# A change to a kernel

A Trainium2 kernel in raw Bass. Each change is traced through the code before it is run; then its result is given, and at the end why.

## The inputs

From the reference program:

~~~python
D_MODEL = 1024
BATCH = 1
SEQ = 512
DEPTH = 1
CHUNK = 64
QBLK = 128
A_QBLK = CHUNK
HEAD_DIM = 64
A_HEADS = 8
A_DIM = A_HEADS * HEAD_DIM
IDX_HEADS = 8
IDX_DIM = 64
TOPK_MAX = 256
B_HEADS = 8
B_DIM = B_HEADS * HEAD_DIM
C_HEADS = 4
C_HEAD_DIM = 128
C_DIM = C_HEADS * C_HEAD_DIM
N_MEM = 256
N_BRANCH = 3
D_FF = ((8 * D_MODEL // 3 + 255) // 256) * 256
REL_BUCKETS = 32
REL_MAX_DIST = 128
EPS = 1e-6
SPLIT_SIZES = (A_DIM, A_DIM, A_DIM, IDX_HEADS * IDX_DIM, IDX_DIM, IDX_HEADS,
               B_DIM, B_DIM, B_DIM, C_DIM, N_BRANCH * D_MODEL)
N_IN = sum(SPLIT_SIZES)
DEPTH_2 = 2
N_A = DEPTH_2 // 2
N_B = DEPTH_2 - N_A
PLE_DIM = 256
ROPE_THETA = 10000.0
A_HEADS_2 = 4
A_DQK = 128
A_DV = 256
A_QK = A_HEADS_2 * A_DQK
A_VW = A_HEADS_2 * A_DV
A_CONV = 4
A_CHUNK = 64
A_COLS = 2 * A_QK + 3 * A_VW + 2 * A_HEADS_2
B_KV_HEADS = 4
B_HD = 128
DILATED_GROUPS = ((128, 1), (512, 4), (2048, 16))
B_GROUPS = len(DILATED_GROUPS)
B_QW = B_GROUPS * B_KV_HEADS * B_HD
def setup_inputs(seed=0):
    out = dict(first_inputs(seed))
    for name, value in second_inputs(seed + 1).items():
        if name != "x":
            out[name + "_2"] = value
    return out
def setup_inputs(seed=0):
    import zlib
    import numpy as np
    out = dict(_drawn_inputs(seed))
    spreads = {}
    factors = {'b_gate': 8.0,
     'g_mem': 8.0,
     'g_mix_post': 3.319,
     'g_ffn_pre': 3.147,
     'g_ffn_post': 4.719,
     'hnorm_a_2': 3.598,
     'norm_kv_2': 8.0,
     'knorm_2': 8.0,
     'norm_b_2': 8.0,
     'qnorm_b_2': 8.0,
     'ple_norm_2': 7.307}
    for name, (base, spread) in spreads.items():
        noise = np.random.default_rng([zlib.crc32(name.encode()), seed]).standard_normal(out[name].shape)
        drawn = base * np.exp(spread * noise) if base else spread * noise
        out[name] = __import__('jax').numpy.asarray(drawn.astype(out[name].dtype))
    for name, factor in factors.items():
        out[name] = (out[name] * factor).astype(out[name].dtype)
    return out
~~~

## The kernel

This version passes the check below. Parts that the changes do not touch are left out, as marked.

~~~python
from contextlib import ExitStack
import math
import numpy as np
import concourse.bass as bass
from concourse import mybir
F32 = mybir.dt.float32
F32R = mybir.dt.float32r
ALU = mybir.AluOpType
ACT = mybir.ActivationFunctionType
AX_X = mybir.AxisListType.X
ds = bass.ds
P = 128
S = 512
NT = S // P
D = 1024
KD = D // P
SLAB = 2048
HALF = 512
# ... lines 19 to 30 left out
STAGES = [("mk", 2), ("mv", 2), ("cq", 2), ("ik", 1), ("iq", 2), ("aqk", 4), ("av", 2), ("bqk", 4),
# ... lines 32 to 37 left out
BASE, EV_A, EV_V, COUNT = {}, {}, {}, dict(STAGES)
# ... lines 39 to 41 left out
        BASE[name], EV_A[name], EV_V[name] = g, a, v
# ... lines 43 to 62 left out
        first = 2 * (BASE[SEAMS[name]] % 2)
# ... lines 64 to 109 left out
LAG_T, LAG_OUT = 3, 4
# ... lines 111 to 113 left out
IK_W = 72
# ... lines 115 to 127 left out
def at(base, i, o, unroll=2):
    return base + o + unroll * i, (base + o) % 2, (base + o) // 2 + unroll // 2 * i
def over_slabs(eng, stage, body, first=0, count=None, unroll=2):
# ... lines 131 to 142 left out
def _program(nc, A, ctx):
    SB0 = 16512
    ARENA = 115
    def place(name, kib, words, dtype=F32, parts=P):
        return nc.alloc_sbuf_tensor_at(name, [parts, words], dtype, offset=SB0 + int(kib * 1024))
    def arena(name, kib, words, dtype=F32, parts=P):
        return place(name, ARENA + kib, words, dtype, parts)
    def sem(name):
        return ctx.enter_context(nc.semaphore(name))
# ... lines 152 to 156 left out
    h_hi = place("h_hi", 64, KD * S, F32R)
    h_lo = place("h_lo", 80, KD * S, F32R)
# ... lines 159 to 161 left out
    gain_row = place("gain_row", 108.5, D)
    col = place("col", 112.5, V_ROWS)
    SMALL = [113.0]
    def small(name, words):
        t = place(name, SMALL[0], words)
# ... lines 167 to 199 left out
    mkT, mv = arena("mkT", 64, 4 * N_MEM), arena("mv", 68, 2 * HALF)
# ... lines 201 to 205 left out
    yb_hi, yb_lo = arena("yb_hi", 16, 4 * S, F32R), arena("yb_lo", 24, 4 * S, F32R)
    bv = arena("bv", 64, NT * HALF)
    stick_a = [arena(f"stick_a{n}", k, PACK) for n, k in enumerate((72, 82, 48, 53))]
    sp_raw, sp_hi, sp_lo = arena("sp_raw", 77, PACK), arena("sp_hi", 87, PACK, F32R), arena("sp_lo", 58, PACK, F32R)
    sums_r = place("sums_r", 103.5, 2 * P, F32R)
    aqkT = arena("aqkT", 32, 8 * S)
    ya_hi, ya_lo = arena("ya_hi", 32, 4 * S, F32R), arena("ya_lo", 40, 4 * S, F32R)
    av = arena("av", 58, NT * HALF)
    onehot = arena("onehot", 54, SPAN, parts=BUCKETS)
    rel_sb = arena("rel_sb", 57, 8, parts=BUCKETS)
    bias_row = arena("bias_row", 60, SPAN, parts=8)
    bias = arena("bias", 66, 8 * S)
# ... lines 218 to 223 stand in the diff
    rows_out = arena("rows_out", 0, ROW)
    f_hi, f_lo = arena("f_hi", 0, NF * S, F32R), arena("f_lo", 44, NF * S, F32R)
    ff_sig, ff_prod = arena("ff_sig", 88, S), arena("ff_prod", 90, S)
    y_hi, y_lo = [ya_hi, yb_hi, yc_hi], [ya_lo, yb_lo, yc_lo]
    qk2T = arena("qk2T", 0, KD * S)
    V1W = 257
# ... lines 230 to 233 left out
    decay = [arena("decay0", 65, PACK), place("decay1", 99.5, PACK)]
    wts = [arena("wts0", 70, PACK), place("wts1", 85, PACK)]
    rows4 = [arena(n, 75 + 2 * i, S, parts=4) for i, n in enumerate(["i_row", "f_row", "nf_row", "a_row", "m_row", "em_row"])]
    i_row, f_row, nf_row, a_row, m_row, em_row = rows4
    m_all = [arena(f"m_all{h}", 75 + 2 * h, S) for h in range(3)] + [place("m_all3", 106.5, S)]
    y2_hi, y2_lo = arena("y2_hi", 0, KD * S, F32R), arena("y2_lo", 65, KD * S, F32R)
    ple_proj, ple_gate = arena("ple_proj", 33, ROW), arena("ple_gate", 49, ROW)
    p_rows = place("p_rows", 64, NT * 256)
    pT_hi, pT_lo = place("pT_hi", 68, 2 * S, F32R), place("pT_lo", 72, 2 * S, F32R)
    hk_hi, hk_lo = arena("hk_hi", 0, KD * S, F32R), arena("hk_lo", 16, KD * S, F32R)
    xs_b = arena("xs_b", 48, ROW)
    k3, v3 = arena("k3", 40, NT * HALF), arena("v3", 32, NT * HALF)
    k3T, z3T = arena("k3T", 24, 4 * S), arena("z3T", 40, 4 * S)
    q3 = [arena(f"q3{g}", 48 + 8 * g, NT * HALF) for g in range(3)]
    q3T = arena("q3T", 0, 12 * S)
    rope_gc, rope_gs = arena("rope_gc", 72, NT * P), arena("rope_gs", 74, NT * P)
    rope_u = [arena("rope_u0", 76, HALF), arena("rope_u1", 82, HALF)]
    rope_sq = arena("rope_sq", 84, NT * HALF)
# ... lines 252 to 254 left out
    prob3T = [place(f"prob3T{a}", 80 + 2 * a, S) for a in range(2)]
    prob_y = place("prob_y", 84, S)
    y3_hi, y3_lo = place("y3_hi", 64, 4 * S, F32R), place("y3_lo", 72, 4 * S, F32R)
    banks = ctx.enter_context(nc.psum_tensor("banks", [P, 8, 512], F32))
# ... lines 259 to 261 left out
    ld_vec, ld_const, ld_ident, ld_vec0 = sem("ld_vec"), sem("ld_const"), sem("ld_identity"), sem("ld_first_vec")
    first_rows, first_half_hi = sem("first_rows_loaded"), sem("first_halves_hi")
    root_diag_made, root_row, mk_scaled = sem("root_diagonal_made"), sem("root_row_made"), sem("mk_scaled")
    ld_x, ld_mem = [sem("ld_x0"), sem("ld_x1")], [sem("ld_mem0"), sem("ld_mem1")]
    ld_onehot, bias_out, ld_bias, ld_gain, ld_p = (sem(n) for n in ("ld_onehot", "bias_out", "ld_bias", "ld_gain", "ld_p"))
    ld_gates, ld_late = sem("ld_gates"), sem("ld_late")
    row_out, row_in = sem("stabiliser_row_out"), sem("stabiliser_rows_in")
    slab_in = [sem("slab_in0"), sem("slab_in1")]
    hi_made, lo_made, slab_used = sem("hi_made"), sem("lo_made"), sem("slab_used")
    ev_a, ev_v = sem("emptied_by_scalar"), sem("emptied_by_vector")
    raw_init = sem("raw_init")
    t_done, t_hi, t_lo = sem("transposed"), sem("transposed_hi"), sem("transposed_lo")
    n_sq, n_ms, n_rs, n_xs = sem("norm_sumsq"), sem("norm_meansq"), sem("norm_rstd"), sem("norm_scaled")
    n_xs_act = sem("norm_scaled_by_act")
    r_tile, r_cols, tile_done = sem("resid_tile_updated"), sem("resid_cols_updated"), sem("whole_tile_done")
    chain_v, chain_a = sem("vector_chain"), sem("scalar_chain")
    col_made, bias_mm, bias_row_made = sem("col_made"), sem("bias_mm"), sem("bias_row_made")
    x_mm, x_relu, x_acc = sem("index_mm"), sem("index_relu"), sem("index_acc")
    at_log, at_neg, at_exp, at_norm = sem("logits"), sem("logits_negated"), sem("exponents"), sem("probs")
    at_tr, at_trc, at_out, at_hi, at_lo = (sem(n) for n in ("probs_T", "probs_T_copied", "attn_out", "attn_hi", "attn_lo"))
    selected = sem("selected")
# ... lines 283 to 288 stand in the diff
    merge_step, ffn_step = sem("merge_step"), sem("ffn_step")
    lo_merged, lo_ffn, cv_mul = sem("merged_lo_made"), sem("ffn_lo_made"), sem("conv_first_silu")
    iw_T, iw_made = sem("index_weights_T"), sem("index_weights")
    m_abs, m_rows, m_colT, m_cols = (sem(n) for n in ("gate_rows_ln", "gate_rows", "gate_cols_T", "gate_cols"))
    m_s, m_e, m_em, m_w, m_out, m_h, m_ss, m_ms, m_rs, m_y = (sem(n) for n in (
        "mlstm_s", "mlstm_decay", "mlstm_masked", "mlstm_w", "mlstm_out", "mlstm_h", "mlstm_ss", "mlstm_ms", "mlstm_rs", "mlstm_y"))
    v1_ones = sem("v1_ones")
    rp_pow = sem("rope_k_pow")
    rp_sq, rp_ms, rp_rs, rp_done, rp_T, rp_Tc = (sem(n) for n in (
        "rope_squares", "rope_ms", "rope_rs", "rope_done", "rope_T", "rope_T_copied"))
    w_sum = sem("window_sums")
    iq_lo = sem("first_index_query_lo")
    seam_lo, rows_made = sem("seam_slab_lo_piece"), sem("projected_rows_gained")
    first_lo = sem("first_slabs_lo")
    out_done = sem("out_done")
    def slot_of(tensor, slot, words=SLAB):
        return tensor[:, slot * SLAB:slot * SLAB + words]
    def wait_tile(eng, stage, t, c=0):
        if t < NT - 1:
            eng.wait_ge(tile_done, (NT - 1) * (GROUP_NO[stage] + c) + t + 1)
        else:
            eng.wait_ge(slab_used, BASE[stage] + COUNT[stage] // GROUPS[stage] * (c + 1))
# ... lines 311 to 322 left out
    def _(sp):
        first = slot_of(raw, 0).rearrange("p (k c) -> p k c", k=KD)
# ... lines 325 to 332 left out
        def load(stage, pieces, first=0, count=None, unroll=2):
            def body(i, s, j):
                g, slot, _ = at(BASE[stage], i, s, unroll)
                if BASE[stage] + s >= 2:
                    sp.wait_ge(lo_made, g - 1)
                for dst, src in pieces(slot, s, j):
                    sp.dma_start(dst, src).then_inc(slab_in[slot], 16)
            over_slabs(sp, stage, body, first, count, unroll)
        def columns(w, c0, rows=D, width=256):
            kt = rows // P
            def pieces(slot, s, j):
                dst = slot_of(raw, slot, kt * width).rearrange("p (k c) -> p k c", k=kt)
# ... lines 345 to 347 left out
        def load_wide(stage, w):
            per = COUNT[stage] // WIDE[stage]
            for s in range(COUNT[stage]):
                g = BASE[stage] + s
                c, row = s // per, s % per * HALF
                dst = slot_of(raw, g % 2).rearrange("p (k c) -> p k c", k=4)
                sp.wait_ge(lo_made, g - 1)
# ... lines 355 to 361 left out
        def index_pieces(slot, s, j):
            dst = slot_of(raw, slot, KD * IK_W).rearrange("p (k c) -> p k c", k=KD)
# ... lines 364 to 381 left out
        with sp.Fori(0, KD // 2) as i:
            for s in range(6):
                g, slot, _ = at(BASE["gate"], i, s, 6)
                branch, col0 = s % 3, (2 * i + s // 3) * P
                up = A[("w_up_a", "w_up_b", "w_up_c")[branch]]
                sp.wait_ge(lo_made, g - 1)
                sp.dma_start(slot_of(raw, slot, KD * P).rearrange("p (k c) -> p k c", k=KD),
                             w_in[:, ds(C_GATE + branch * D + col0, P)].rearrange("(k p) c -> p k c", p=P)).then_inc(slab_in[slot], 16)
# ... lines 390 to 392 left out
        def ffn_pieces(slot, s, j):
            dst = slot_of(raw, slot).rearrange("p (b k c) -> p b k c", b=2, k=KD)
# ... lines 395 to 397 left out
        def gate_pieces(slot, s, j):
            dst = slot_of(raw, slot, KD * P).rearrange("p (k c) -> p k c", k=KD)
# ... lines 400 to 421 left out
    def _(pool):
# ... lines 423 to 562 left out
        for step in range(16):
# ... lines 564 to 577 left out
    def _(pe):
        def mm(out, lhsT, rhs, start, stop, **kw):
            return pe.matmul(out, lhsT, rhs, start=start, stop=stop, **kw)
        def mm3(out, l_hi, l_lo, r_hi, r_lo, start, stop):
            mm(out, l_hi, r_hi, start, False)
            mm(out, l_hi, r_lo, False, False)
            return mm(out, l_lo, r_hi, False, stop)
# ... lines 585 to 606 left out
        def wait_slab(stage, i, s, j, unroll=2, whole=True):
            g, slot, _ = at(BASE[stage], i, s, unroll)
            for ev, table, share in ((ev_a, EV_A, 0), (ev_v, EV_V, 1)):
                if stage in WHOLE or SHARES.get(stage, (1, 1))[share] == 0:
                    pe.wait_ge(ev, table[stage])
                elif BASE[stage] + s >= 2:
                    pe.wait_ge(ev, table[stage] + j - 1)
            if whole:
                pe.wait_ge(lo_made, g + 1)
            return slot
# ... lines 617 to 642 left out
        def gemm_T(stage, x_hi, x_lo, kt=KD, tok=S, first=0, count=None, after=None, whole=True):
            def body(i, s, j, ready=None):
                slot = wait_slab(stage, i, s, j, whole=whole or ready is None)
                hi = slot_of(w_hi, slot).rearrange("p (k c) -> p k c", k=kt)
                lo = slot_of(w_lo, slot).rearrange("p (k c) -> p k c", k=kt)
# ... lines 648 to 655 left out
        def gemm_wide(stage, c, x_hi, x_lo, half, kt=KD, ready=None, bank_free=None, between=None, after_tile=None):
            per = kt // 4
            for s in range(per):
                g = BASE[stage] + per * c + s
                pe.wait_ge(lo_made, g + 1)
                hi, lo = (slot_of(w, g % 2).rearrange("p (k c) -> p k c", k=4) for w in (w_hi, w_lo))
# ... lines 662 to 679 left out
        def gemm_rows(stage, x_hi, x_lo, kt=KD, tok=S, width=256, first=0, count=None, after=None, between=None, whole=True, begun=0):
            def body(i, s, j, ready=None):
                slot = wait_slab(stage, i, s, j, whole=whole or ready is None)
                hi = slot_of(w_hi, slot, kt * width).rearrange("p (k c) -> p k c", k=kt)
                lo = slot_of(w_lo, slot, kt * width).rearrange("p (k c) -> p k c", k=kt)
# ... lines 685 to 739 left out
        def products_beside(beside, step):
            for stage, s, b, k in in_step(beside, step):
# ... lines 742 to 747 left out
                if in_pieces and b == 0 and k == 6:
                    pe.wait_ge(lo_made, BASE["iq"] + 1)
                hi, lo = (slot_of(w, slot).rearrange("p (k c) -> p k c", k=KD) for w in (w_hi, w_lo))
                ins = mm3(banks[:, 2 * slot + b, :], hi[:, k, b * P:(b + 1) * P], lo[:, k, b * P:(b + 1) * P],
                          h_hi[:, k * S:(k + 1) * S], h_lo[:, k * S:(k + 1) * S], k == 0, k == KD - 1)
                if (b, k) == (1, KD - 1):
                    ins.then_inc(slab_used, 1)
        slot = wait_slab("ik", 0, 0, 0)
        hi, lo = (slot_of(w, slot, KD * IK_W).rearrange("p (k c) -> p k c", k=KD) for w in (w_hi, w_lo))
# ... lines 757 to 759 left out
        ins.then_inc(slab_used, 1)
        pe.wait_ge(t_lo, TR["ffnA"])
        pe.wait_ge(ev_a, EV_A["ik"])
        pe.wait_ge(ev_v, EV_V["ik"])
        U_C, U_A, U_D = 0, 16, 48
        for step in range(16 + LAG_OUT):
# ... lines 766 to 784 left out
            if step == 1:
                pe.wait_ge(ev_v, EV_V["ik"] + 1)
# ... lines 787 to 789 left out
            for j, pair, t in score_pairs(step):
                pe.wait_ge(ev_a, EV_A["iq"] + 1 + pair // 2)
                pe.wait_ge(ev_v, EV_V["iq"] + 1 + pair // 2)
                if j:
                    pe.wait_ge(x_relu, 2 * j)
                for b in range(2):
                    rows = slice(64 * b, 64 * b + 64)
                    mm(banks[:, score_bank(j) + b, 0:(t + 1) * P], iqT[rows, pair * S + t * P:pair * S + (t + 1) * P],
# ... lines 798 to 802 left out
        gemm_T("aqk", h_hi, h_lo, first=1, count=3)
        gemm_rows("av", h_hi, h_lo)
        def pair_logits(n):
            pe.wait_ge(at_neg, U_A + n)
            for m in (n, n + 1):
# ... lines 808 to 810 left out
                mm(banks[:, 4 + m % 2, 0:w], aqkT[rows, (h // 2) * S + t * P:(h // 2) * S + (t + 1) * P],
                   aqkT[rows, (4 + h // 2) * S:(4 + h // 2) * S + w], True, True).then_inc(at_log, 1)
        def pair_outputs(n):
            pe.wait_ge(at_trc, U_A + n + 2)
            if n == 0:
                pe.wait_ge(ev_a, EV_A["bqk"])
                pe.wait_ge(ev_v, EV_V["bqk"])
            pair, t = n // 8, n % 8 // 2
            if t == 0:
                pe.wait_ge(at_lo, 4 + pair)
            for kt in range(t + 1):
                for b in range(2):
                    h = 2 * pair + b
                    ins = mm(banks[64 * b:64 * b + 64, 7, t * P:(t + 1) * P], av[:, kt * HALF + h * 64:kt * HALF + (h + 1) * 64],
# ... lines 825 to 827 left out
        def first_rows_of_bv(k0, k1):
            slot = wait_slab("bv", 0, 0, 0)
            hi, lo = (slot_of(w, slot).rearrange("p (k c) -> p k c", k=KD) for w in (w_hi, w_lo))
            for k in range(k0, k1):
                mm3(banks[:, 2 * slot, 0:256], h_hi[:, k * S:k * S + P], h_lo[:, k * S:k * S + P], hi[:, k, :], lo[:, k, :], k == 0, k == KD - 1)
        for step in range(32 + LAG_OUT):
            if step < 32 and step % 2 == 0:
                pair_logits(step)
            if step >= 33:
                first_rows_of_bv(*((0, 3), (3, 6), (6, 8))[step - 33])
            if 0 <= step - LAG_T < 32:
                u = U_A + step - LAG_T
                attn_transposes(u, prob[u % 4], head_and_tile(u - U_A)[1] + 1)
            if step > LAG_OUT and step % 2 == 1:
                pair_outputs(step - LAG_OUT - 1)
# ... lines 843 to 862 stand in the diff
            rows = slice(64 * (h % 2), 64 * (h % 2) + 64)
            for kt in tiles:
                ins = mm(stick_tiles(h)[kt], bqkT[rows, (4 + h // 2) * S + kt * P:(4 + h // 2) * S + (kt + 1) * P],
                         bqkT[rows, (h // 2) * S + kt * P:(h // 2 + 1) * S], kt != 3, False, skip_group_check=True)
            ins.then_inc(st_z, 1)
        def stick_sums(h, part, pairs):
            for jt, kt in pairs:
                off = (kt - jt) * P
                ins = mm(stick_tiles(h)[jt][:, off:], sums_r[:, 0:P] if jt == kt else sums_r[:, P:2 * P],
                         part[:, TILE_AT[kt]:TILE_AT[kt] + TILE_N[kt]], False, part is sp_lo and kt == NT - 1, skip_group_check=True)
# ... lines 873 to 884 stand in the diff
            pe.wait_ge(at_lo, 8)
            pe.wait_ge(ev_a, EV_A["bv"] + 1)
            pe.wait_ge(ev_v, EV_V["bv"] + 1)
            stick_z_mm(0, (1, 3, 2))
# ... lines 889 to 895 stand in the diff
                        pe.wait_ge(st_a, 2 * (step - 2) + n + 1)
                    stick_z_mm(step, tiles)
            if step == 3:
                pe.wait_ge(ev_a, EV_A["gate"])
                pe.wait_ge(ev_v, EV_V["gate"])
            if step >= 3 and step % 2 == 1:
                stick_pair((step - 3) // 2)
# ... lines 903 to 910 stand in the diff
                pe.wait_ge(st_sp, 2 * h + 1)
# ... lines 912 to 929 stand in the diff
                gate_slab(i, s)
        def gemm_whole(stage, x_hi, x_lo, ready=None, ahead_of_last=None):
            n = COUNT[stage]
            turns = [(s, [(q, t) for q in range(2) for t in range(NT)] if s else [(q, t) for p in (2, 0) for q in range(2) for t in (p, p + 1)])
                     for s in range(n - 2)]
            last = ((n - 2, (0, 1, 2)), (n - 1, (0, 1)), (n - 2, (3,)), (n - 1, (2, 3))) if n > 1 else ((0, range(NT)),)
            for s, tiles in last:
                turns.append((s, [(q, t) for t in tiles for q in range(2)]))
            for s, products in turns:
                slot = (BASE[stage] + s) % 2
                pe.wait_ge(lo_made, BASE[stage] + s + 1)
                hi, lo = (slot_of(w, slot).rearrange("p (q d) -> p q d", q=2) for w in (w_hi, w_lo))
                for q, t in products:
                    k = 2 * s + q
                    if ready is not None and t == (0 if s else 2):
# ... lines 945 to 947 left out
                    if n == 1 and q == 0:
                        pe.wait_ge(ev_v, EV_V[stage] - 6 + 2 * t)
                    elif s == 0 and (q, t) == (0, 0):
                        wait_emptied(EV_A[stage], EV_V[stage])
                    at_ = slice(k * S + t * P, k * S + (t + 1) * P)
                    for half in range(2):
                        c = slice(half * 512, half * 512 + 512)
                        ins = mm3(banks[:, 2 * t + half, :], x_hi[:, at_], x_lo[:, at_], hi[:, q, c], lo[:, q, c],
# ... lines 956 to 958 left out
                if s == 0 or t == NT - 1:
                    ins.then_inc(slab_used, 1)
        def pieces_in(stage, s, first_piece, at_products):
            def ready(b, k):
                if (b, k) in at_products:
# ... lines 964 to 966 left out
                    else:
                        pe.wait_ge(lo_made, BASE[stage] + s + 1)
            return ready
        def by_halves(name, slabs):
            for half, t0 in (("A", 0), ("B", 2)):
# ... lines 972 to 975 left out
                for n, (bank, blocks, weights_of, made) in enumerate(slabs):
                    for b, k in [(b, k) for k0 in (0, 4) for b in range(blocks) for k in range(k0, k0 + 4)]:
# ... lines 978 to 984 left out
                        ins = mm3(banks[:, bank + b, c], weights_of(w_hi, b, k), weights_of(w_lo, b, k), h_hi[:, at_], h_lo[:, at_],
                                  k == 0, k == KD - 1)
                    if half == "B":
                        ins.then_inc(slab_used, 1)
        gemm_whole("wout", merged_hi, merged_lo, lambda k: pe.wait_ge(lo_merged, k + 1))
        def ffn_weights(slot):
            return lambda w, b, k: slot_of(w, slot).rearrange("p (b k c) -> p b k c", b=2, k=KD)[:, b, k]
        def body_ffn(i, s, j, ready=None):
            slot = wait_slab("ffn_in", i, s, j, whole=ready is None)
            for b in range(2):
                hi, lo = (slot_of(w, slot).rearrange("p (b k c) -> p b k c", b=2, k=KD) for w in (w_hi, w_lo))
# ... lines 996 to 1000 left out
            ins.then_inc(slab_used, 1)
# ... lines 1002 to 1016 left out
        wait_emptied(EV_A["v2"], EV_V["v2"])
        gemm_wide("v2", 1, h_hi, h_lo, 0)
        for c in range(2):
            wait_emptied(EV_A["v2"] + 2 * (c + 1), EV_V["v2"] + 2 * (c + 1))
            gemm_wide("o2", c, h_hi, h_lo, 1 - c)
        def gate_columns():
            pe.wait_ge(m_rows, 2)
            pe.wait_ge(ev_v, EV_V["z2"] + 4)
# ... lines 1025 to 1035 left out
        for step in range(1, 4 + 1):
# ... lines 1037 to 1064 left out
        def gated_addition(g_name, gate_stage, plain_stage, p_hi, p_lo, between=None):
            def rows_ahead(first, count):
                for k in range(first, first + count):
                    bank = transposed_bank(g_name, k)
# ... lines 1069 to 1118 left out
        for s in range(COUNT["z3"]):
            g = BASE["z3"] + s
            pe.wait_ge(lo_made, g + 1)
            hi, lo = (slot_of(w, g % 2).rearrange("p (k c) -> p k c", k=KD) for w in (w_hi, w_lo))
# ... lines 1123 to 1152 left out
        for step in range(16 + LAG_OUT):
# ... lines 1154 to 1186 left out
    def _(act):
# ... lines 1188 to 1208 left out
        def each_slab(stage, empty, first=0, count=None, unroll=2, split_first=True):
            def body(i, s, j, split=True):
                if split:
                    split_hi(i, stage, s, unroll)
                g, slot, _ = at(BASE[stage], i, s, unroll)
# ... lines 1214 to 1221 left out
        def to_T(dst, tok=S, scale=1.0, shift=0):
# ... lines 1223 to 1225 left out
        def to_rows(dst, width, tiles=NT):
# ... lines 1227 to 1268 left out
        def transposed_hi(name, tiles, gain, dst, tok=S, first=0):
# ... lines 1270 to 1278 left out
        def copy_probs(u, dst, n, tr=None):
# ... lines 1280 to 1326 left out
        act.wait_ge(slab_used, BASE["mv"] + 2)
# ... lines 1328 to 1334 left out
        def beside(slabs, step, empty):
            for stage, s in slabs_finished(slabs, step):
                act.wait_ge(slab_used, BASE[stage] + s + 1)
# ... lines 1338 to 1340 left out
        def index_keys(i, s, j, slot):
            act.activation(ikT[0:64, :], banks[0:64, 2 * slot, :], ACT.Copy)
            act.activation(ikT[64:128, :], banks[0:64, 2 * slot, :], ACT.Copy).then_inc(ev_a, 1)
# ... lines 1344 to 1354 left out
        for step in range(16 + LAG_OUT):
# ... lines 1356 to 1361 left out
            if (step - LAG_OUT) % 4 == 3 and step >= LAG_OUT:
                h = (step - LAG_OUT) // 4
                act.wait_ge(at_out, U_C + 4 * h + 4)
                act.activation(yc_hi[:, h * S:(h + 1) * S], banks[:, 7, :], ACT.Copy).then_inc(at_hi, 1)
# ... lines 1366 to 1373 left out
        each_slab("av", to_rows(av, HALF))
        empty_a = {("bqk", s): to_T(bqkT, scale=0.125 if s < 2 else 1.0) for s in range(4)}
        for step in range(32 + LAG_OUT):
# ... lines 1377 to 1381 left out
            if (step - LAG_OUT) % 8 == 7 and step >= LAG_OUT:
                pair = (step - LAG_OUT) // 8
                act.wait_ge(at_out, U_A + 8 * pair + 8)
                act.activation(ya_hi[:, pair * S:(pair + 1) * S], banks[:, 7, :], ACT.Copy).then_inc(at_hi, 1)
            beside(BESIDE_A, step, empty_a)
        each_slab("bv", to_rows(bv, HALF), 0, 1)
        split_hi(0, "bv", 1)
# ... lines 1389 to 1393 left out
        for step in range(8 + 2):
            if step < 8:
# ... lines 1396 to 1400 left out
                for n, c in enumerate((LATER, FIRST)):
                    act.wait_ge(st_z, 2 * step + n + 1)
                    made.append(chained(act.activation(e[:, c], z[:, c], ACT.Abs)))
                for n, c in enumerate((LATER, FIRST)):
                    act.wait_ge(chain_a, made[n])
                    made[n] = chained(act.activation(e[:, c], e[:, c], ACT.Exp, scale=-1.0))
            for n, c in enumerate((LATER, FIRST)):
# ... lines 1408 to 1410 left out
                if 1 <= step <= 8:
                    h = step - 1
                    act.wait_ge(st_r, 2 * h + n + 1)
                    act.activation(stick_a[h % 4][:, c], flat[:, stick_at(h) + c.start:stick_at(h) + c.stop], ACT.Exp).then_inc(st_a, 1)
            if step == 0:
                act.wait_ge(slab_used, BASE["bv"] + 2)
                to_rows(bv, HALF)(0, 1, 1, (BASE["bv"] + 1) % 2)
            if step == 2:
                split_hi(0, "gate", 0, 6)
            if step >= 3 and step % 2 == 1:
                pair = (step - 3) // 2
# ... lines 1422 to 1443 stand in the diff
        def scaled_rows(norm, first):
            act.wait_ge(n_rs, PRE_ROOTS[norm])
            for t in range(first, NT):
                m = NT * NORMS[norm] + t
                act.activation(xs[:, t * D:(t + 1) * D], R3[:, t], ACT.Copy, scale=rstd[:, m:m + 1]).then_inc(n_xs_act, 1)
        def projection_squares(stage, post, pre, name, split_first, split_second):
# ... lines 1450 to 1477 left out
        act.wait_ge(ev_v, EV_V["ffn_in"])
        act.dma_start(gain_row[:], A["g_ffn_post"].partition_broadcast(P)).then_inc(ld_gain, 16)
        def ffn_gate(i, s, j, slot):
            act.wait_ge(ev_v, EV_V["ffn_in"] + j)
            act.activation(ff_sig[:], banks[:, 2 * slot, :], ACT.Sigmoid).then_inc(ev_a, 1)
        act.preload_act_table_set("sigmoid_and_others")
        for s in range(2):
            act.wait_ge(slab_used, BASE["ffn_in"] + s + 1)
# ... lines 1486 to 1491 left out
        act.wait_ge(ev_v, EV_V["gt2"])
        act.dma_start(gain_row[:, 0:P], A["knorm_2"].partition_broadcast(P)).then_inc(ld_gain, 16)
        act.dma_start(gain_row[:, P:2 * P], A["qnorm_b_2"].partition_broadcast(P)).then_inc(ld_gain, 16)
        def conv_sigmoid(i, s, j, slot):
            act.wait_ge(cv, 2 * j + 1)
            act.activation(convsig[0][:], conv[0][:], ACT.Sigmoid).then_inc(cv_sig, 1)
            act.wait_ge(cv, 2 * j + 2)
            act.activation(convsig[1][:], conv[1][:], ACT.Sigmoid).then_inc(ev_a, 1)
        act.wait_ge(slab_used, BASE["qk2"])
# ... lines 1501 to 1512 left out
        for c in range(2):
            split_group("v2", c, c > 0)
            for t in (0, 2):
                wait_tile(act, "v2", t, c)
                act.activation(rows_v[:, t, 2 * c:2 * c + 2, 0:256], banks[:, 4 * (1 - c) + t, :].rearrange("p (h c) -> p h c", h=2),
                               ACT.Copy).then_inc(ev_a, 1)
# ... lines 1519 to 1541 left out
        act.wait_ge(slab_used, BASE["wout2"])
        load_p(0)
        for step in range(4 + 2):
# ... lines 1545 to 1616 left out
        def rope_copies(group):
            half = (group + 1) % 2
            for h in range(4):
                n = 4 * group + h
                dst = k3T[:, h * S:(h + 1) * S] if group == 0 else q3T[:, (n - 4) * S:(n - 3) * S]
# ... lines 1622 to 1659 left out
        for step in range(16 + LAG_OUT):
# ... lines 1661 to 1677 left out
    def _(dve):
# ... lines 1679 to 1683 left out
        def each_slab(stage, empty, first=0, count=None):
            def body(i, s, j):
                g, slot, _ = at(BASE[stage], i, s)
# ... lines 1687 to 1689 left out
        def to_T(dst, tok=S, scale=1.0):
# ... lines 1691 to 1693 left out
        def to_rows(dst, width, tiles=NT):
# ... lines 1695 to 1722 left out
        def scaled_rows(norm, root_no, src, dst, tiles=NT):
# ... lines 1724 to 1733 left out
        def transposed_lo(name, tiles, gain, hi, lo, tok=S, first=0):
# ... lines 1735 to 1785 left out
        def index_sums(step):
            for j, pair, t in score_pairs(step):
                for b in range(2):
# ... lines 1789 to 1794 left out
                    else:
                        dve.wait_ge(x_acc, 2 * j + 1 if b else 2 * j - 4)
                        dve.scalar_tensor_tensor(out=score_row(t), in0=r, scalar=w, in1=score_row(t), op0=ALU.mult, op1=ALU.add).then_inc(x_acc, 1)
        each_slab("ik", index_weights)
        empty_c = {("iq", 0): to_T(iqT), ("iq", 1): to_T(iqT), ("aqk", 0): to_T(aqkT, scale=0.125)}
        for step in range(16 + LAG_OUT):
# ... lines 1801 to 1817 left out
        for step in (14, 15):
# ... lines 1819 to 1842 left out
        for n, (stage, s, empty) in enumerate(to_empty):
# ... lines 1844 to 1851 left out
            dve.wait_ge(slab_used, BASE[stage] + s + 1)
            empty(0, s, s, (BASE[stage] + s) % 2)
        empty_a = {("bqk", s): to_T(bqkT, scale=0.125 if s < 2 else 1.0) for s in range(4)}
        for step in range(32 + LAG_OUT):
            if step < 32:
# ... lines 1857 to 1861 left out
                dve.tensor_tensor_reduce(out=prob[u % 4][:, 0:n], in0=banks[:, 4 + u % 2, 0:n], in1=offset[step % 2][:, 0:n], scale=-1.0,
                                         scalar=3.0e38, op0=ALU.add, op1=ALU.min,
# ... lines 1864 to 1866 left out
            if (step - LAG_OUT) % 8 == 7 and step >= LAG_OUT:
                pair = (step - LAG_OUT) // 8
                output_lo(5 + pair, banks[:, 7, :], ya_hi, ya_lo, pair)
            beside(BESIDE_A, step, empty_a)
        each_slab("bv", to_rows(bv, HALF), 0, 1)
        dve.tensor_copy(sums_r[:], sq[:, SQ["ntri"] * P:(SQ["ntri"] + 2) * P]).then_inc(sums_made, 1)
        for step in range(8 + 2):
            for n, c in enumerate((LATER, FIRST)) if step < 8 else ():
# ... lines 1875 to 1878 left out
                link(dve.scalar_tensor_tensor(out=sp_raw[:, c], in0=flat[:, at_z + c.start:at_z + c.stop], scalar=0.0,
                                              in1=stick_a[step % 4][:, c], op0=ALU.max, op1=ALU.add))
# ... lines 1881 to 1889 left out
                    dve.wait_ge(st_r, 2 * step)
                dve.tensor_copy(sp_hi[:, c], sp_raw[:, c]).then_inc(st_sp, 1)
                dve.wait_ge(st_sp, 2 * step + n + 1)
                dve.tensor_tensor(sp_lo[:, c], sp_raw[:, c], sp_hi[:, c].bitcast(F32), ALU.subtract).then_inc(st_sl, 1)
            if step == 0:
                dve.wait_ge(slab_used, BASE["bv"] + 2)
                to_rows(bv, HALF)(0, 1, 1, (BASE["bv"] + 1) % 2)
# ... lines 1897 to 1921 stand in the diff
            roots = {}
            def post_mean(t):
                dve.wait_ge(n_sq, squares_no(post, t, False))
                roots[post, t] = mean_squares(post, 1, t)
            def pre_mean(t, tiles=1):
                dve.wait_ge(n_sq, squares_no(post, t + tiles - 1, True))
# ... lines 1928 to 1933 left out
            def added(t):
                if t < NT - 1:
                    dve.wait_ge(rows_made, rows_before + t + 1)
                else:
                    dve.wait_ge(ev_v, EV_V[stage] + 1)
                dve.wait_ge(n_rs, roots[post, t])
                dve.scalar_tensor_tensor(out=R3[:, t], in0=rows_out[:, t * D:(t + 1) * D], scalar=root_of(post, t), in1=R3[:, t],
                                         op0=ALU.mult, op1=ALU.add).then_inc(r_tile, 1)
# ... lines 1942 to 1966 left out
        def ffn_product(i, s, j, slot):
            dve.wait_ge(ev_a, EV_A["ffn_in"] + j + 1)
# ... lines 1969 to 1971 left out
            dve.wait_ge(ev_v, EV_V["ffn_in"] + j + 1)
            hi, lo = f_hi[:, ds(j * S, S)], f_lo[:, ds(j * S, S)]
            dve.tensor_copy(hi, ff_prod[:]).then_inc(ffn_step, 1)
            dve.wait_ge(ffn_step, 2 * j + 2)
            dve.tensor_tensor(lo, ff_prod[:], hi.bitcast(F32), ALU.subtract).then_inc(lo_ffn, 1)
# ... lines 1977 to 1980 left out
        dve.wait_ge(slab_used, BASE["gt2"] + 1)
# ... lines 1982 to 1984 left out
        dve.tensor_scalar(i_row[:], gt_bank[0:4, :], gate_bias[0:4, 0:1], None, ALU.add).then_inc(ev_v, 1)
        dve.wait_ge(ev_v, EV_V["qk2"])
        dve.tensor_scalar(f_row[:], f_row[:], gate_bias[0:4, 1:2], None, ALU.add).then_inc(m_rows, 1)
        for s in range(COUNT["qk2"]):
            slot = (BASE["qk2"] + s) % 2
            dve.wait_ge(slab_used, BASE["qk2"] + s + 1)
            for b in range(2):
                f, bank, acc = 2 * s + b, banks[:, 2 * slot + b, :], conv[b]
# ... lines 1993 to 2000 left out
            for b in range(2):
# ... lines 2002 to 2004 left out
                else:
                    dve.wait_ge(ev_a, EV_A["qk2"] + s + 1)
# ... lines 2007 to 2009 left out
            dve.wait_ge(ev_v, EV_V["qk2"] + s + 1)
# ... lines 2011 to 2016 left out
        dve.tensor_tensor(em_row[:], f_row[:], m_row[:], ALU.subtract).then_inc(m_rows, 1)
# ... lines 2018 to 2039 left out
        for step in range(4 + 2):
# ... lines 2041 to 2111 left out
        def rope_rows(group):
            dst = k3 if group == 0 else q3[group - 1]
            half = 0 if group == 0 else (group + 1) % 2
            for t in range(NT):
                bank, turned = banks[:, 4 * half + t, :], rope_u[t % 2]
# ... lines 2117 to 2180 left out
        for step in range(16 + LAG_OUT):
# ... lines 2182 to 2188 left out
            if (step - LAG_OUT) % 4 == 3 and step >= LAG_OUT:
                h = (step - LAG_OUT) // 4
                y, hi, lo = prob_y[:], y3_hi[:, h * S:(h + 1) * S], y3_lo[:, h * S:(h + 1) * S]
# ... lines 2192 to 2228 left out
~~~

## The check

Each version is built for the chip and then run in the instruction-level simulator with its race detector on. The run must end, and the outputs must be finite and agree with the reference within bounds. A version can fail by a data race, a semaphore race, a deadlock, NaN or inf, wrong values, a read of memory that it has not written, or a refusal by the build. The simulator fills memory that was never written with NaN and refuses most reads of bytes that still belong to an earlier tile.

## Change 1, to the kernel above

~~~diff
--- before.py
+++ after.py
@@ -218,6 +218,7 @@
     offset = [arena(f"offset{a}", 53 + 2 * a, S) for a in range(2)]
     prob = [arena(f"prob{a}", 82 + 2 * a, S) for a in range(4)]
     probT = [place(f"probT{a}", 99.5 + 2 * a, S) for a in range(2)]
+    early_logits, early_up = (place(n, 99.5 + 2 * a, S) for a, n in enumerate(("early_logits", "early_up")))
     merged_hi, merged_lo = arena("merged_hi", 48, KD * S, F32R), arena("merged_lo", 64, KD * S, F32R)
     gate = [arena(f"gate{a}", 80 + 2 * a, S) for a in range(2)]
     term, summed = arena("term", 84, S), arena("summed", 86, S)
@@ -283,6 +284,7 @@
     sums_made, st_sl = sem("sums_constants"), sem("stick_sp_lo")
     at_y = sem("attn_bank_read")
     mask_made, offset_made = sem("masks_made"), sem("offset_made")
+    early_gate_done, early_out = sem("early_gate_logits_done"), sem("early_gate_block_copied")
     st_z, st_ln, st_sp, st_r, st_a, st_am, st_pv, st_hi, st_lo = (sem(n) for n in (
         "stick_z", "stick_ln", "stick_sp", "stick_r", "stick_a", "stick_masked", "stick_pv", "stick_hi", "stick_lo"))
     cv, cv_sig = sem("conv_done"), sem("conv_sig")
@@ -843,20 +845,37 @@
             products_beside(BESIDE_A, step)
         def gate_weights(slot):
             return (slot_of(w, slot, 12 * P).rearrange("p (k c) -> p k c", k=12) for w in (w_hi, w_lo))
-        def gate_logits(slot, first, stop):
+        def gate_logits(slot, bank, first, stop):
             hi, lo = gate_weights(slot)
             for k in range(first, stop):
-                mm3(banks[:, 2 * slot, :], hi[:, k], lo[:, k], h_hi[:, k * S:(k + 1) * S], h_lo[:, k * S:(k + 1) * S], k == 0, k == KD - 1)
-        def gate_slab(i, s, up_free=None, begun=0):
+                ins = mm3(banks[:, bank, :], hi[:, k], lo[:, k], h_hi[:, k * S:(k + 1) * S], h_lo[:, k * S:(k + 1) * S], k == 0, k == KD - 1)
+            return ins
+        def gate_up(slot, bank, s, first, stop):
+            hi, lo = gate_weights(slot)
+            for k in range(first, stop):
+                ins = mm3(banks[:, bank, :], hi[:, KD + k], lo[:, KD + k], y_hi[s % 3][:, k * S:(k + 1) * S],
+                          y_lo[s % 3][:, k * S:(k + 1) * S], k == 0, k == 3)
+            return ins
+        def gate_slab(i, s):
             slot = wait_slab("gate", i, s, s + 6 * i, 6)
-            hi, lo = gate_weights(slot)
-            gate_logits(slot, begun, KD)
-            if up_free is not None:
-                up_free()
-            for k in range(4):
-                ins = mm3(banks[:, 2 * slot + 1, :], hi[:, KD + k], lo[:, KD + k], y_hi[s % 3][:, k * S:(k + 1) * S],
-                          y_lo[s % 3][:, k * S:(k + 1) * S], k == 0, k == 3)
-            ins.then_inc(slab_used, 1)
+            gate_logits(slot, 2 * slot, 0, KD)
+            gate_up(slot, 2 * slot + 1, s, 0, 4).then_inc(slab_used, 1)
+        EARLY = BASE["gate"] % 2
+        def early_products(first, stop):
+            for n in range(first, stop):
+                if n == 0:
+                    pe.wait_ge(lo_made, BASE["gate"] + 1)
+                    pe.wait_ge(ev_v, EV_V["bv"] + 1)
+                if n < KD:
+                    ins = gate_logits(EARLY, 1, n, n + 1)
+                    if n == KD - 1:
+                        ins.then_inc(early_gate_done, 1)
+                else:
+                    if n == KD:
+                        pe.wait_ge(early_out, 1)
+                    ins = gate_up(EARLY, 1, 0, n - KD, n - KD + 1)
+                    if n == KD + 3:
+                        ins.then_inc(slab_used, 1)
         def stick_tiles(h):
             return [flat[:, stick_at(h) + TILE_AT[kt]:stick_at(h) + TILE_AT[kt] + TILE_N[kt]] for kt in range(NT)]
         def stick_z_mm(h, tiles):
@@ -873,12 +892,12 @@
             return ins
         def stick_pair(p):
             pe.wait_ge(st_am, 2 * p + 2)
-            if p >= 2:
-                pe.wait_ge(st_lo, p - 1)
+            if p >= 1:
+                pe.wait_ge(st_lo, p)
             for kt in range(NT):
                 for b in range(2):
                     h = 2 * p + b
-                    ins = mm(banks[64 * b:64 * b + 64, p % 2, kt * P:], bv[:, kt * HALF + h * 64:kt * HALF + (h + 1) * 64],
+                    ins = mm(banks[64 * b:64 * b + 64, 0, kt * P:], bv[:, kt * HALF + h * 64:kt * HALF + (h + 1) * 64],
                              stick_a[h % 4][:, TILE_AT[kt]:TILE_AT[kt] + TILE_N[kt]], kt == 0, kt == NT - 1, skip_group_check=True)
             ins.then_inc(st_pv, 1)
         def first_stick_z():
@@ -889,7 +908,10 @@
             stick_z_mm(0, (0,))
         gemm_rows("bv", h_hi, h_lo, count=1, begun=KD)
         gemm_rows("bv", h_hi, h_lo, first=1, count=1, between=first_stick_z)
+        BEFORE_Z = {2: (2, 3), 3: (4, 5), 4: (6, 7), 6: (8, 9), 7: (10, 11)}
+        BEFORE_FIRST = {1: (0, 2), 2: (3, 4), 3: (5, 6), 4: (7, 8), 6: (9, 10), 7: (11, 12)}
         for step in range(1, 8 + 2):
+            early_products(*BEFORE_Z.get(step, (0, 0)))
             if step < 8:
                 for n, tiles in enumerate(((1, 3, 2), (0,))):
                     if step >= 2:
@@ -903,8 +925,9 @@
             if step == 1:
                 pe.wait_ge(sums_made, 1)
             if step == 8:
-                pe.wait_ge(st_a, 14)
-                gate_logits(wait_slab("gate", 0, 0, 0, 6), 0, 2)
+                pe.wait_ge(early_out, 2)
+                pe.wait_ge(lo_made, BASE["gate"] + 2)
+                gate_logits(1 - EARLY, 1, 0, 3)
             if step <= 8:
                 h = step - 1
                 later = [(jt, kt) for kt in range(1, NT) for jt in range(1, kt + 1)]
@@ -912,18 +935,22 @@
                 stick_sums(h, sp_hi, later)
                 pe.wait_ge(st_sl, 2 * h + 1)
                 stick_sums(h, sp_lo, later).then_inc(st_r, 1)
+                early_products(*BEFORE_FIRST.get(step, (0, 0)))
                 if step == 8:
-                    gate_logits(BASE["gate"] % 2, 2, 3)
+                    gate_logits(1 - EARLY, 1, 3, 4)
                 first = [(0, kt) for kt in range(NT)]
                 pe.wait_ge(st_sp, 2 * h + 2)
                 stick_sums(h, sp_hi, first)
                 pe.wait_ge(st_sl, 2 * h + 2)
                 stick_sums(h, sp_lo, first).then_inc(st_r, 1)
             if step == 8:
-                gate_slab(0, 0, begun=3)
-        pe.wait_ge(st_lo, 3)
-        gate_slab(0, 1, lambda: pe.wait_ge(st_lo, 4))
-        for s in range(2, 6):
+                gate_logits(1 - EARLY, 1, 4, KD)
+        slot = wait_slab("gate", 0, 2, 2, 6)
+        gate_logits(slot, 2 * slot, 0, KD)
+        pe.wait_ge(st_lo, 4)
+        gate_up(1 - EARLY, 0, 1, 0, 4).then_inc(slab_used, 1)
+        gate_up(slot, 2 * slot + 1, 2, 0, 4).then_inc(slab_used, 1)
+        for s in range(3, 6):
             gate_slab(0, s)
         with pe.Fori(1, KD // 2) as i:
             for s in range(6):
@@ -1422,22 +1449,31 @@
                 if pair == 3:
                     split_hi(0, "gate", 1, 6)
                 act.wait_ge(st_pv, pair + 1)
-                act.activation(yb_hi[:, pair * S:(pair + 1) * S], banks[:, pair % 2, :], ACT.Copy).then_inc(st_hi, 1)
+                act.activation(yb_hi[:, pair * S:(pair + 1) * S], banks[:, 0, :], ACT.Copy).then_inc(st_hi, 1)
+            if step == 4:
+                act.wait_ge(early_gate_done, 1)
+                act.activation(early_logits[:], banks[:, 1, :], ACT.Copy).then_inc(early_out, 1)
+            if step == 7:
+                act.wait_ge(slab_used, BASE["gate"] + 1)
+                act.activation(early_up[:], banks[:, 1, :], ACT.Copy).then_inc(early_out, 1)
         act.wait_ge(st_r, 16)
         act.preload_act_table_set("sigmoid_and_others")
-        def gate_of(i, s, j, slot):
+        def gate_of(i, s, j, slot, logits=None):
             act.wait_ge(ev_v, EV_V["gate"] + j - 1)
             ft = 2 * i + s // 3
-            act.activation(gate[slot][:], banks[:, 2 * slot, :], ACT.Sigmoid,
+            act.activation(gate[slot][:], banks[:, 2 * slot, :] if logits is None else logits, ACT.Sigmoid,
                            bias=col[:, ds(V_BGATE + KD * (s % 3) + ft, 1)]).then_inc(ev_a, 1)
-        def gate_slab(i, s, split=True):
+        def gate_slab(i, s, split=True, logits=None):
             if split:
                 split_hi(i, "gate", s, 6)
             g, slot, _ = at(BASE["gate"], i, s, 6)
             act.wait_ge(slab_used, g + 1)
-            gate_of(i, s, s + 6 * i, slot)
-        for s in range(6):
-            gate_slab(0, s, s > 1)
+            gate_of(i, s, s + 6 * i, slot, logits)
+        act.wait_ge(early_out, 1)
+        gate_slab(0, 0, False, early_logits[:])
+        gate_slab(0, 1, False, banks[:, 1, :])
+        for s in range(2, 6):
+            gate_slab(0, s)
         with act.Fori(1, KD // 2) as i:
             for s in range(6):
                 gate_slab(i, s)
@@ -1897,25 +1933,32 @@
             if step >= 3 and step % 2 == 1:
                 pair = (step - 3) // 2
                 dve.wait_ge(st_hi, pair + 1)
-                dve.tensor_tensor(yb_lo[:, pair * S:(pair + 1) * S], banks[:, pair % 2, :], yb_hi[:, pair * S:(pair + 1) * S].bitcast(F32),
+                dve.tensor_tensor(yb_lo[:, pair * S:(pair + 1) * S], banks[:, 0, :], yb_hi[:, pair * S:(pair + 1) * S].bitcast(F32),
                                   ALU.subtract).then_inc(st_lo, 1)
-        with dve.Fori(0, KD // 2) as i:
+        def gated(i, s, up=None):
+            g, slot, _ = at(BASE["gate"], i, s, 6)
+            j, ft, branch = s + 6 * i, 2 * i + s // 3, s % 3
+            dve.wait_ge(ev_a, EV_A["gate"] + j + 1)
+            dst = summed if branch == 0 else term
+            dve.tensor_tensor(dst[:], gate[slot][:], banks[:, 2 * slot + 1, :] if up is None else up, ALU.mult).then_inc(ev_v, 1)
+            dve.wait_ge(ev_v, EV_V["gate"] + j + 1)
+            if branch:
+                dve.tensor_tensor(summed[:], summed[:], term[:], ALU.add).then_inc(merge_step, 1)
+                dve.wait_ge(merge_step, 3 * ft + branch)
+            if branch == 2:
+                hi, lo = merged_hi[:, ds(ft * S, S)], merged_lo[:, ds(ft * S, S)]
+                dve.tensor_copy(hi, summed[:]).then_inc(merge_step, 1)
+                dve.wait_ge(merge_step, 3 * ft + 3)
+                dve.tensor_tensor(lo, summed[:], hi.bitcast(F32), ALU.subtract).then_inc(lo_merged, 1)
+                dve.wait_ge(lo_merged, ft + 1)
+        dve.wait_ge(early_out, 2)
+        gated(0, 0, early_up[:])
+        gated(0, 1, banks[:, 0, :])
+        for s in range(2, 6):
+            gated(0, s)
+        with dve.Fori(1, KD // 2) as i:
             for s in range(6):
-                g, slot, _ = at(BASE["gate"], i, s, 6)
-                j, ft, branch = s + 6 * i, 2 * i + s // 3, s % 3
-                dve.wait_ge(ev_a, EV_A["gate"] + j + 1)
-                dst = summed if branch == 0 else term
-                dve.tensor_tensor(dst[:], gate[slot][:], banks[:, 2 * slot + 1, :], ALU.mult).then_inc(ev_v, 1)
-                dve.wait_ge(ev_v, EV_V["gate"] + j + 1)
-                if branch:
-                    dve.tensor_tensor(summed[:], summed[:], term[:], ALU.add).then_inc(merge_step, 1)
-                    dve.wait_ge(merge_step, 3 * ft + branch)
-                if branch == 2:
-                    hi, lo = merged_hi[:, ds(ft * S, S)], merged_lo[:, ds(ft * S, S)]
-                    dve.tensor_copy(hi, summed[:]).then_inc(merge_step, 1)
-                    dve.wait_ge(merge_step, 3 * ft + 3)
-                    dve.tensor_tensor(lo, summed[:], hi.bitcast(F32), ALU.subtract).then_inc(lo_merged, 1)
-                    dve.wait_ge(lo_merged, ft + 1)
+                gated(i, s)
         def projection(stage, post, pre, gains_loaded, tiles_before, name):
             dve.wait_ge(ld_gain, gains_loaded)
             rows_before = 3 * (stage == "ffn_out")
~~~

### Trace

1. Hunks in order.
   - `early_logits` and `early_up` are placed at 99.5 and 101.5 KiB, 512 words each.
   - Semaphores `early_gate_done` and `early_out` are added.
   - PE: `gate_logits` takes a bank. `gate_up` and `early_products` are new, the latter on bank 1.
   - PE: `stick_pair` always writes bank 0, with its `st_lo` wait tightened.
   - PE: tables `BEFORE_Z` and `BEFORE_FIRST` place the early products in steps 1 to 7.
   - PE: step 8 waits on `early_out` 2 and `lo_made` for gate slab 1. Slabs 1 and 2 are reworked after the loop.
   - ACT: reads pairs from bank 0, copies bank 1 at steps 4 and 7, and passes logits explicitly for slabs 0 and 1.
   - DVE: reads pairs from bank 0. `gated` is factored out, with slabs 0 and 1 given explicit operands.

2. Space. 99.5 + 2 = 101.5, and 101.5 + 2 = 103.5 KiB, where `sums_r` begins, so the two buffers touch it without overlap. They alias `probT` (attention A) and later `decay1`. `probT`'s last reader is `pair_outputs` on PE, far ahead of ACT's copy at step 4, which waits on `early_gate_done`, raised by PE later in its own order. No fault here.

3. Slots. The printed stages give 2+2+2+1+2+4+2+4 = 19 before whatever follows `bqk`, an odd number. Bv has 2 slabs (the PE calls cover 0 and 1). The deleted `st_a` 14 wait guarded bank `2 * slot` against head 6, and the deleted `st_lo` 3 and 4 waits guarded slab 1's banks against pairs 2 and 3 in banks 0 and 1. So gate slab 0 has slot 1 and slab 1 has slot 0, and `EARLY` = 1. By parity, bv slab 0 used banks 2 and 3 and bv slab 1 used banks 0 and 1.

4. Pair outputs in bank 0. `stick_pair(1)` waits `st_lo` 1, raised by DVE's last read of pair 0. DVE itself waits on `st_hi`, so ACT's read is done too. Pairs 2 and 3 wait for 2 and 3. This single-buffering is ordered.

5. First early products: `BEFORE_FIRST[1] = (0, 2)`. At PE step 1, n = 0, the code is `pe.wait_ge(lo_made, BASE["gate"] + 1)` and then `pe.wait_ge(ev_v, EV_V["bv"] + 1)`. Which instruction makes slab 0 available? `wait_slab` waits `lo_made` >= g + 1 before reading both `w_hi` and `w_lo`, so the count g + 1 stands for both pieces of slab g. The high piece comes from ACT's `split_hi`. For gate slab 0 that is the unchanged line in ACT's stick loop: `if step == 2: split_hi(0, "gate", 0, 6)`. The bodies of `split_hi` and of Pool's low split are left out. The low piece is the raw value less the high piece, and PE reads `w_hi` on the strength of `lo_made` alone, so that count must follow ACT's split.

6. When can ACT reach that line? ACT's queue is strict FIFO, as the Trainium skill's PSUM page says of engine queues. At ACT step 2, before the split, stands `act.wait_ge(st_z, 2 * step + n + 1)`, that is 5 for n = 0 and 6 for n = 1. Count of `st_z`, one per `stick_z_mm` call:
   - head 0, from `first_stick_z`: 1, 2
   - head 1, PE step 1: 3, 4
   - head 2, PE step 2: 5, 6

7. PE order in step 1: z of head 1 (`st_z` = 4), the wait on `sums_made`, sums of head 0 for the later tiles (`st_r` = 1), then `early_products(0, 2)`, which waits for `lo_made` = gate + 1. The z products of head 2 are in step 2, behind this wait. The Trainium skill's TensorE page says that only LDWEIGHTS are pulled ahead and matmuls keep program order, and a wait on PE holds what follows it.

   The cycle: PE step 1 waits for gate slab 0's low piece; that waits for ACT's split at step 2; ACT is held at `st_z` >= 5; `st_z` 5 comes from PE step 2.

   ACT may be held even earlier. At ACT step 1 it needs `st_r` 1 and 2, and `st_r` 2 is the increment of the `first` sums of head 0, which stand after `early_products(0, 2)`. ACT therefore stops in step 1 at `st_r` >= 2.

8. Can the split come from elsewhere? ACT's explicit splits run bv slab 1 (before the loop), gate slab 0 (step 2), gate slab 1 (`pair == 3`), then slabs 2 and up inside `gate_slab`. A second split of gate slab 0 would break the one-per-slab count. The diff's line offsets (912 to 935, growing by 4, then 1422 to 1449) leave no unshown ACT edit between. Before the change, PE first used this slab at step 8, after `st_a` 14, so the split at ACT step 2 was early enough.

9. Step 8. `pe.wait_ge(lo_made, BASE["gate"] + 2)` stands ahead of head 7's sums. Gate slab 1's split is at ACT step 9, since pair 3 gives (9 - 3) // 2. ACT step 8 first waits `st_r` 15 and 16, which PE raises only after its own wait. That is a second cycle of the same kind, independent of the first.

10. Bank 1 on first use. DVE and ACT empty bv slab 1 at their step 0. The per-slab rule in `wait_slab` (`table[stage] + j - 1`) gives one increment per slab, so slab 1 emptied is `EV_V["bv"] + 2`, while the new wait asks for + 1, already asked by `first_stick_z`. Does anything else order it? `st_sl` 1 is raised before DVE's `to_rows` at step 0, so it does not. The `lo_made` wait ahead of it would, through ACT's program order, cover ACT's reads if it could be met, and DVE's reads would need a further link. As bank 1's emptying engine is in left-out lines, this remains only a possible race, and it lies behind the blocked wait.

11. Other waits. ACT step 4 waits `early_gate_done`, from product n = 7. `BEFORE_FIRST[4] = (7, 8)` comes before head 3's first sums in PE step 4, needing nothing of ACT step 4's tail. `gate_up` n = 8 at PE step 6 waits `early_out` 1 from ACT step 4. Product 11, in `BEFORE_FIRST[7] = (11, 12)`, raises `slab_used` for ACT step 7. These are consistent. The products cover 0 to 11 once each: 0-1, 2, 3, 4, 5, 6, 7, 8, 9, 10, 11.

12. Ranking. The circular wait at PE step 1 is met first and holds on every schedule. The one at step 8 would be met next. The weak `ev_v` wait guards an access that PE never issues. The expectation is a deadlock among PE, ACT and the low-piece split. The remaining doubt is the unseen body of `split_hi`.

Verdict before the run: it deadlocks (chance of passing: 6 in 100).

### Result

The version failed with a data race.

~~~text
PsumBankConflict: PSUM bank conflict (core 0): PE WRITE(banks) and the earlier DVE READ(banks) both use PSUM bank 1, partitions 0-31, and nothing orders them: the earlier instruction is DVE instruction #374 and engine PE is only synchronized with DVE instructions through #369.
Prior Instruction I-10706 : DVE TensorCopy wait:S[slab_used]>=21 out=[dt.float32@bv_98_set+1280:[[2048, 128], [512, 2], [1, 256]]] in=[dt.float32@banks_set+512:[[4096, 128], [1, 512]]]  update:S[emptied_by_vector]++1
Current Instruction I-3157 :  PE Matmult wait:S[emptied_by_vector]>=20 out=[dt.float32@banks_set+512:[[4096, 128], [1, 512]]] in=[dt.float32r@h_hi_53_set:[[4096, 128], [1, 512]], dt.float32r@w_hi_51_set+2048:[[4096, 128], [1, 128]]] start_tensor_calc=True stop_tensor_calc=False tile_size=(128, 128) tile_position=(0, 0) 
~~~

## Trying a fix

Step 10 found this. With `EV_V["bv"]` at 19, PE's wait for 20 counts only bv slab 0; DVE #374, waiting on `slab_used` 21, reads bank 1 for slab 1 and raises 21. PE is synchronized only through #369. The wait needs `EV_V["bv"] + 2`.

~~~diff
--- before.py
+++ after.py
@@ -866,5 +866,5 @@
                 if n == 0:
                     pe.wait_ge(lo_made, BASE["gate"] + 1)
-                    pe.wait_ge(ev_v, EV_V["bv"] + 1)
+                    pe.wait_ge(ev_v, EV_V["bv"] + 2)
                 if n < KD:
                     ins = gate_logits(EARLY, 1, n, n + 1)
~~~

Count 21 follows DVE's bank 1 read at its step 0, which needs nothing from PE after `early_products(0, 2)`, so the wait adds no cycle. The reported matmul stands behind the `lo_made` wait, so step 7's cycle evidently did not stop PE; likely `split_hi` works one slab ahead, which would clear step 9 too. Pair reads, early copies and slabs 1 to 3 have waits. The left-out split bodies remain the main risk. Chance of passing: 86 in 100.

The patched version passed the check.

The run confirms that with `EV_V["bv"] + 2` the race is gone and the program ends; the patched version was not run on a chip. This cures the fault: bank 1 is written only after DVE's copy. PE also holds what stands behind this wait, the `first` sums of head 0 included, until that copy is done. The forecast's reading of `split_hi` as one slab ahead is a guess at left-out lines, which the pass fits but does not prove.

## Why change 1 failed

The rule that decides the case is that PE and DVE must be ordered on one PSUM bank and quadrant. It comes from the message and from the Trainium skill's PSUM page. Before the change, `pe.wait_ge(ev_v, EV_V["gate"])` at PE step 3 stood ahead of `stick_pair(1)`, the first pair written to bank 1. A chip can be harmed: overlap raises `PSUM_COLLISION` with wrong reads, and an earlier matmul overwrites bv values not yet copied.

The trace in hindsight. Step 10 found the exact fault in the count and saw that `st_sl` 1 does not cover `to_rows`, but called it only a possible race behind a blocked wait. Step 12 is false in saying that the weak wait guards an access that PE never issues and that a deadlock comes first: the reported matmul is that access. Before the run, the new wait could be compared with the one at PE step 3, which the moved write now precedes.

Steps 5, 7 and 8 are wrong in their conclusion, while step 6's count of `st_z` holds. The three took the printed `split_hi(0, "gate", 0, 6)` at ACT step 2 as the only way to meet `lo_made`, though the makers of that count were unseen. The reported matmul stands after that wait on PE, so the wait was met. Step 9's cycle falls too: the patched version keeps `pe.wait_ge(lo_made, BASE["gate"] + 2)` and both placements of the splits, and it ends. How these counts are reached early is not printed. Step 10's claim that the first `lo_made` wait would cover ACT's reads of bv slab 1 rests on the same placement of the split and has no support either.

To carry over. When matmuls are moved earlier into a reused PSUM bank, compute the count raised by the last access of each other engine to that bank and quadrant, and check that the new wait, or a chain through other waits, covers it. Check also whether the moved write now precedes an older wait that gave this order. Do not let a deadlock inferred from unseen increments outrank such a printed count.
